# A change to a kernel

A Trainium2 kernel in raw Bass. Each change is traced through the code before it is run; then its result is given, and at the end why.

## The inputs

From the reference program:

~~~python
D_MODEL = 1024
BATCH = 1
SEQ = 512
DEPTH = 1
HEAD_DIM = 64
N_ATTN_HEADS = 8
ATTN_WIDTH = N_ATTN_HEADS * HEAD_DIM
N_RWKV_HEADS = 8
RWKV_WIDTH = N_RWKV_HEADS * HEAD_DIM
MIX_WIDTH = ATTN_WIDTH + RWKV_WIDTH
RWKV_DECAY_LORA = 32
RWKV_AAA_LORA = 32
RWKV_GATE_LORA = 96
RWKV_SHIFT_WIDTH = 3 * RWKV_WIDTH + RWKV_DECAY_LORA + RWKV_AAA_LORA + RWKV_GATE_LORA
IN_PROJ_WIDTH = 3 * ATTN_WIDTH + RWKV_SHIFT_WIDTH
RWKV_DECAY_SCALE = math.exp(-0.5)
RWKV_GN_EPS = HEAD_DIM * 1e-5
MOBA_BLOCK = 256
MOBA_TOPK = 3
MOBA_QCHUNK = 32
N_EXPERTS = 32
TOP_K = 4
D_EXPERT = D_MODEL
SWIGLU_LIMIT = 7.0
SWIGLU_ALPHA = 1.702
MOE_BLOCK = 256
NORM_EPS = 1e-6
NEG_INF = -1e30
kernel_name = "hymba_moba_rwkv7_gptoss_moe_block"
_drawn_inputs = setup_inputs
def setup_inputs(seed: int = 0) -> dict:
    key = jax.random.key(seed)
    ks = jax.random.split(key, 32)
    L, D, E, F = DEPTH, D_MODEL, N_EXPERTS, D_EXPERT
    nrm = lambda k, shape, s: jax.random.normal(k, shape, jnp.float32) * s
    return {
        "x": nrm(ks[0], (BATCH, SEQ, D), 1.0),
        "norm_mix_g": 1.0 + nrm(ks[1], (L, D), 0.05),
        "w_in": nrm(ks[2], (L, D, IN_PROJ_WIDTH), D ** -0.5),
        "attn_norm_g": 1.0 + nrm(ks[3], (L, ATTN_WIDTH), 0.05),
        "rwkv_mu": jax.random.uniform(ks[4], (L, RWKV_SHIFT_WIDTH), jnp.float32),
        "rwkv_w0": nrm(ks[5], (L, RWKV_WIDTH), 0.5),
        "rwkv_w2": nrm(ks[6], (L, RWKV_DECAY_LORA, RWKV_WIDTH), 0.1),
        "rwkv_a0": nrm(ks[7], (L, RWKV_WIDTH), 0.1),
        "rwkv_a2": nrm(ks[8], (L, RWKV_AAA_LORA, RWKV_WIDTH), 0.1),
        "rwkv_g2": nrm(ks[9], (L, RWKV_GATE_LORA, RWKV_WIDTH), RWKV_GATE_LORA ** -0.5),
        "rwkv_k_k": 0.85 + nrm(ks[10], (L, RWKV_WIDTH), 0.05),
        "rwkv_k_a": 1.0 + nrm(ks[11], (L, RWKV_WIDTH), 0.05),
        "rwkv_r_k": nrm(ks[12], (L, N_RWKV_HEADS, HEAD_DIM), 0.1),
        "rwkv_ln_g": 1.0 + nrm(ks[13], (L, RWKV_WIDTH), 0.05),
        "rwkv_ln_b": nrm(ks[14], (L, RWKV_WIDTH), 0.01),
        "w_out": nrm(ks[15], (L, MIX_WIDTH, D), MIX_WIDTH ** -0.5),
        "norm_ffn_g": 1.0 + nrm(ks[16], (L, D), 0.05),
        "w_router": nrm(ks[17], (L, D, E), D ** -0.5),
        "b_router": nrm(ks[18], (L, E), 0.01),
        "moe_w_gate": nrm(ks[19], (L, E, D, F), D ** -0.5),
        "moe_b_gate": nrm(ks[20], (L, E, F), 0.01),
        "moe_w_up": nrm(ks[21], (L, E, D, F), D ** -0.5),
        "moe_b_up": nrm(ks[22], (L, E, F), 0.01),
        "moe_w_down": nrm(ks[23], (L, E, F, D), F ** -0.5),
        "moe_b_down": nrm(ks[24], (L, E, D), 0.01),
        "norm_final_g": 1.0 + nrm(ks[25], (D,), 0.05),
    }
def setup_inputs(seed=0):
    import zlib
    import numpy as np
    out = dict(_drawn_inputs(seed))
    spreads = {}
    factors = {'rwkv_k_k': 15.085,
     'rwkv_ln_b': 5.495,
     'b_router': 2.725,
     'moe_b_gate': 8.0,
     'moe_b_up': 22.06,
     'moe_b_down': 8.0}
    for name, (base, spread) in spreads.items():
        noise = np.random.default_rng([zlib.crc32(name.encode()), seed]).standard_normal(out[name].shape)
        drawn = base * np.exp(spread * noise) if base else spread * noise
        out[name] = __import__('jax').numpy.asarray(drawn.astype(out[name].dtype))
    for name, factor in factors.items():
        out[name] = (out[name] * factor).astype(out[name].dtype)
    return out
~~~

## The kernel

This version passes the check below. Parts that the changes do not touch are left out, as marked.

~~~python
import math
from contextlib import ExitStack
import concourse.bass as bass
from concourse import mybir
def hymba_block(nc, t_in, out):
    F32, F32R, BF16 = mybir.dt.float32, mybir.dt.float32r, mybir.dt.bfloat16
    I32, U32 = mybir.dt.int32, mybir.dt.uint32
    ALU = mybir.AluOpType
    ACT = mybir.ActivationFunctionType
    AXX = mybir.AxisListType.X
    ds = bass.ds
    P = 128
    D, SEQ, HD = 1024, 512, 64
    TT = SEQ // P
    KT = D // P
    HP = 4
    CH = 64
    NE, TOPK = 32, 4
# ... lines 19 to 33 left out
    x_d = t_in["x"][0]
    w_in_v = t_in["w_in"][0].rearrange("(p k) n -> p k n", k=KT)
    w_out_v = t_in["w_out"][0].rearrange("(c p) n -> p c n", p=P)
    wg_v = t_in["moe_w_gate"].rearrange("l e (p k) f -> (l e) p (k f)", k=KT)
    wu_v = t_in["moe_w_up"].rearrange("l e (p k) f -> (l e) p (k f)", k=KT)
    wd_v = t_in["moe_w_down"].rearrange("l e (p k) f -> (l e) p (k f)", k=KT)
    ctx = ExitStack()
    def sb(name, shape, dt=F32, scope=None):
        return (scope or ctx).enter_context(nc.sbuf_tensor(name, shape, dt))
    with ctx:
        pair = [ctx.enter_context(nc.psum_tensor(f"banks{2 * i}_{2 * i + 1}", [P, 1024], F32)) for i in range(4)]
        bank = [pair[i // 2][:, (i % 2) * 512:(i % 2) * 512 + 512] for i in range(8)]
        H = sb("residual", [P, TT, D])
# ... lines 47 to 94 left out
        xs = sb("x_scaled", [P, 2, D], scope=pre)
# ... lines 96 to 128 left out
        RSt = sb("r_tile", [P, 2, HP, P], scope=l_scope)
        BP = sb("bonus_product", [P, HP, P], scope=l_scope)
        Bt = sb("b_rows", [P, 2, 8, CH], scope=l_scope)
        T1 = Bt[:, :, :, :].rearrange("p b h d -> p b (h d)")
        Kt = sb("k_rows", [P, 2, 8, CH], scope=l_scope)
        Vt = sb("v_rows", [P, 2, 8, CH], scope=l_scope)
        AZ = sb("a_z0_rows", [P, 2, 8, 2, CH], scope=l_scope)
        TKm = sb("TK_T", [P, 8, CH], scope=l_scope)
        RBm = sb("RB_T", [P, 2, 8, CH], scope=l_scope)
        RKm = sb("RK_T", [P, 2, 8, CH], scope=l_scope)
        UZ = sb("u_z_rows", [P, 2, 8, CH], scope=l_scope)
        R2 = sb("r2_T", [P, HP, P], scope=l_scope)
        ST = sb("state_T", [P, 2, HP, CH], scope=l_scope)
        l_scope.close()
        AsT, Xi, XiT = (H[:, k, :].rearrange("p (b h t) -> p b h t", b=2, h=8) for k in range(3))
        Pm = H[:, 3, 0:512].rearrange("p (h t) -> p h t", h=8)
        MTm = H[:, 3, 512:1024].rearrange("p (c h t) -> p c h t", c=2, h=HP)
        r_scope.close()
        o_scope = ExitStack()
        G = sb("gate_T", [P, HP, 512], scope=o_scope)
        U2 = sb("gn_sq", [P, HP, 512], scope=o_scope)
        NRT1 = sb("gn_inverse_T", [8, 512], scope=o_scope)
        g_ffn = sb("norm_ffn_g", [P, D], scope=o_scope)
        mxh = sb("mix_hi", [P, 8, 512], F32R, scope=o_scope)
        mxl = sb("mix_lo", [P, 8, 512], F32R, scope=o_scope)
        X2T = sb("xn2_T", [P, KT, 512], scope=o_scope)
        LG = sb("logits", [P, TT, NE], scope=o_scope)
        top8 = sb("top8", [P, TT, 8], scope=o_scope)
        idx8 = sb("idx8", [P, TT, 8], U32, scope=o_scope)
        idx8f = sb("idx8f", [P, TT, 8], scope=o_scope)
        OH = sb("onehot", [P, TT, TOPK, NE], scope=o_scope)
        MB = sb("member", [P, TT, NE], BF16, scope=o_scope)
        gsum = sb("gate_sum", [P, TT], scope=o_scope)
        ntop = sb("neg_top", [P, TT], scope=o_scope)
        rgs = sb("gate_rsum", [P, TT], scope=o_scope)
        o_scope.close()
        pre.close()
        BG = sb("gate_bias_rows", [P, D])
        BU = sb("up_bias_rows", [P, D])
        raw2 = sb("expert_w_raw", [P, NRAW2, C])
        whi2 = sb("expert_w_hi", [P, NHL2, C], F32R)
        xn_scope = ExitStack()
        sb("before_xn2", [P, NHL2 - TT, C], scope=xn_scope)
        XN2 = sb("xn2", [P, TT, D], scope=xn_scope)
        xn_scope.close()
        wlo2 = sb("expert_w_lo", [P, NHL2, C], F32R)
        rt = ExitStack()
        sb("before_tables", [P, 5, D], scope=rt)
        nbv = sb("blocks_parts", [P, 4, NE], scope=rt)
        nbl = sb("blocks_of_expert", [P, NE], scope=rt)
        bend = sb("block_end", [P, NE], scope=rt)
        bst = sb("slot_start", [P, NE], scope=rt)
        rank = sb("slot_of_expert", [P, TT, NE], scope=rt)
        dtmp = sb("dest_parts", [P, TT, TOPK, NE], scope=rt)
        gtmp = sb("gate_part", [P, TT, NE], scope=rt)
        dest = sb("dest", [P, TT * TOPK], scope=rt)
        destb = sb("dest_block", [P, TT * TOPK], scope=rt)
        destr = sb("dest_row", [P, TT * TOPK], scope=rt)
        dcmp = sb("dest_cmp", [P, TT * TOPK, NBT], scope=rt)
        ohR = sb("onehot_row", [P, TT * TOPK, P], BF16, scope=rt)
        rhsv = sb("pair_value", [P, 3, TT * TOPK, NBT], BF16, scope=rt)
        ecmp = sb("expert_cmp", [NBT, NE], scope=rt)
        bef = sb("block_expert_f", [NBT, 1], scope=rt)
        slotv = sb("slot_value", [P, 2, NBT], scope=rt)
        skipv = sb("slot_skip", [P, NBT], scope=rt)
        rt.close()
        mo = ctx.enter_context(ExitStack())
        XB = sb("x_block", [P, D], scope=mo)
        xbh = sb("x_block_T_hi", [P, KT, P], F32R, scope=mo)
        xbl = sb("x_block_T_lo", [P, KT, P], F32R, scope=mo)
        hbh = sb("h_block_T_hi", [P, KT, P], F32R, scope=mo)
        hbl = sb("h_block_T_lo", [P, KT, P], F32R, scope=mo)
        now_x = sb("gather_rows", [P, 1], I32, scope=mo)
        now_y = sb("scatter_rows", [P, 1], I32, scope=mo)
        SG = sb("gate_swish", [P, D], scope=mo)
        bd4 = sb("down_bias_rows", [P, D], scope=mo)
        gmapT = sb("gate_of_expert_T", [P, P], scope=mo)
        UP = sb("up_act", [P, D], scope=mo)
        HB = sb("h_block", [P, D], scope=mo)
        YB = sb("y_block", [P, D], scope=mo)
# ... lines 209 to 214 stand in the diff
        def S(name):
            if name not in sems:
                sems[name] = ctx.enter_context(nc.semaphore(name))
            return sems[name]
        class Chain:
            def __init__(self, eng, name):
                self.eng, self.sem, self.base, self.n = eng, S(name), 0, 0
            def link(self, ins):
                self.n += 1
                ins.then_inc(self.sem, 1)
                self.eng.wait_ge(self.sem, self.base + self.n)
        hi_done, lo_done, w_used = S("hi_done"), S("lo_done"), S("weights_used")
        class Ring:
            def __init__(self, raw_, hi_, lo_, nraw, nhl, start, before, per=1):
                self.raw, self.hi, self.lo, self.nraw, self.nhl = raw_, hi_, lo_, nraw, nhl
                self.per = per
                self.landed = [S(f"weights_in_{i}") for i in range(nraw // per)]
                self.start = start
                self.before = before
            def load(self, sp, n, k, src, view=None):
                if not isinstance(n, int) or n >= self.start + self.nraw:
                    sp.wait_ge(lo_done, n - (self.nraw - self.per))
                at = k % self.nraw
                dst = self.raw[:, at:at + self.per, :].rearrange("p c n -> p (c n)")
                sp.dma_start(dst if view is None else view(dst), src).then_inc(self.landed[at // self.per], 16)
            def make_hi(self, act, n, k, turn, width=C):
                at = k % self.nraw // self.per
                act.wait_ge(self.landed[at], 16 * (turn + 1 + self.before[at]))
                if not isinstance(n, int) or n >= self.start + self.nhl:
                    act.wait_ge(w_used, n - (self.nhl - 1))
                act.activation(self.hi[:, k % self.nhl, 0:width], self.raw[:, k % self.nraw, 0:width], ACT.Copy)\
                    .then_inc(hi_done, 1)
            def make_lo(self, dve, n, k, width=C):
                dve.wait_ge(hi_done, n + 1)
                dve.tensor_tensor(self.lo[:, k % self.nhl, 0:width], self.raw[:, k % self.nraw, 0:width],
                                  self.hi[:, k % self.nhl, 0:width].bitcast(F32), ALU.subtract).then_inc(lo_done, 1)
        ring = Ring(raw, whi, wlo, NRAW, NHL, 0, [0] * NRAW)
        PAIR = 2
        xring = Ring(raw2, whi2, wlo2, NRAW2, NHL2, MOE0, [len(range(i, MOE0, NRAW)) for i in range(NRAW2 // PAIR)], PAIR)
        LORA = 6
        IN_GROUPS = (0, 1, 2, LORA, 4, 5, 3)
        CHUNKS = [(g, q) for g in IN_GROUPS for q in range(2 if g == LORA else 4)]
        EVICTED = {2: 0, LORA: 4, 4: 6, 5: 10, 3: 14}
        SLOT0 = 8
        SLOTS = IN_CH - SLOT0
        def in_width(n):
            return 4 * 160 if CHUNKS[n][0] == LORA else C
        def ends_group(n):
            return n < IN_CH and CHUNKS[n][1] == (1 if CHUNKS[n][0] == LORA else 3)
        def mu_column(g, c):
            return 12 + c if g == LORA else 4 * (g - 3) + c
        def shifted(g, c):
            return XL[0:(64, 96)[c], c, :] if g == LORA else (RX, KX, VX)[g - 3][:, c, :]
        def in_bank(g, c):
            return bank[c][0:(64, 96)[c], :] if g == LORA else bank[c]
        def shifts_before(g):
            return EVICTED[g] - 4
        def parts_before(g):
            return {2: 0, LORA: 3, 4: 4, 5: 7, 3: 10}[g]
        UP0 = 16
        def base_of(i):
            return i * PER + (MOE0 + UP0 - PER)
        def slot_turn(i, k):
            return i * (PER // NRAW2) + ((UP0 + k) // NRAW2 - PER // NRAW2)
        def hi_range(act, a, b):
            for n in range(a, b):
                ring.make_hi(act, n, n, n // NRAW, in_width(n) if n < IN_CH else C)
        def lo_range(dve, a, b):
            for n in range(a, b):
                ring.make_lo(dve, n, n, in_width(n) if n < IN_CH else C)
        def three(pe, o, wh, wl, xh, xl, start, stop, w_moving, preset=False):
            for t, (w, x) in enumerate(((wh, xh), (wh, xl), (wl, xh))):
                lhs, rhs = (x, w) if w_moving else (w, x)
                last = pe.matmul(o, lhs, rhs, start=start and t == 0, stop=stop and t == 2, skip_group_check=preset)
            return last
        def bc(ap, shape, axis):
            return ap.unsqueeze(axis).to_broadcast(shape)
        eye8 = bc(eye_c[:, :], [P, 8, CH], 1)
        IS, IV, FB = (0, 1), (2, 3), (4, 5, 6, 7)
        def heads(b):
            return bank[b].rearrange("p (h d) -> p h d", d=CH)
        def pairs_of(b):
            return bank[b].rearrange("p (h t) -> p h t", t=P)
        def two_banks(b, x):
            return pair[b // 2][:, :].rearrange("p (j x h t) -> p x h j t", j=2, x=2, h=HP)[:, x]
        def by_pair(ap):
            return ap.rearrange("p (h j) t -> p h j t", j=2)
        def tiles(ap, tt):
            return ap[:, :, ds(tt * P, P)]
        def tile_chunks(ap, tt):
            return ap.rearrange("p h (c t) -> p h c t", t=CH)[:, :, ds(tt * 2, 2), :]
# ... lines 306 to 313 stand in the diff
                sp.dma_start(H[:, tt, :], x_d[tt * P:(tt + 1) * P, :]).then_inc(S("x_in"), 16)
            for n in range(IN_CH):
                g, q = CHUNKS[n]
                if g != LORA:
                    ring.load(sp, n, n, w_in_v[:, 2 * q:2 * q + 2, 512 * g:512 * g + 512],
                               lambda r: r.rearrange("p (k n) -> p k n", k=2))
                else:
                    ring.load(sp, n, n, w_in_v[:, 4 * q:4 * q + 4, 3072:3232],
                               lambda r: r[:, 0:640].rearrange("p (k n) -> p k n", k=4))
            for c in range(OUT_CH):
                ring.load(sp, IN_CH + c, IN_CH + c, w_out_v[:, c, :])
            sp.wait_ge(S("state_written"), 2 * TT + 1)
            sp.wait_ge(S("rwkv_out"), TT + 1)
            for tt in range(TT):
                sp.dma_start(H[:, tt, :], x_d[tt * P:(tt + 1) * P, :]).then_inc(S("x_in"), 16)
            sp.dma_start(g_ffn[:, :], t_in["norm_ffn_g"][0].partition_broadcast(P)).then_inc(S("g_ffn_in"), 16)
            def first_loads(a, b):
                for c in range(a, b, PAIR):
                    xring.load(sp, MOE0 + c, c, (wg_v if c < 8 else wu_v)[0, :, (c % 8) * C:(c % 8 + PAIR) * C])
            def store_xn2(tt):
                sp.wait_ge(S("xn2_ok"), tt + 1)
# ... lines 335 to 342 stand in the diff
            first_loads(4, 8)
            store_xn2(3)
            first_loads(8, 12)
            def chunk_src(w, e, c):
                return w[ds(e, 1), :, c * C:(c + PAIR) * C].rearrange("o p n -> (o p) n")
            for c in range(12, 16, PAIR):
                xring.load(sp, MOE0 + c, c, wu_v[0, :, (c % 8) * C:(c % 8 + PAIR) * C])
            sp.wait_ge(S("tables_ok"), 1)
            nb = sp.value_load(n_blk[0:1, 0:1], min_val=NE, max_val=NB - 1)
            last_blk = sp.value_load(n_blk[0:1, 1:2], min_val=NE - 1, max_val=NB - 2)
            def expert(j):
                return sp.value_load(blk_exp[0:1, ds(j, 1)], min_val=0, max_val=NE - 1)
            def loads(i, k0, w, e):
                for c in range(0, 8, PAIR):
# ... lines 357 to 367 stand in the diff
            sp.dma_start(g_fin[:, :], t_in["norm_final_g"].partition_broadcast(P)).then_inc(S("late_params_in"), 16)
            for q in range(4):
                sp.dma_start(bd4[32 * q:32 * q + 32, :], t_in["moe_b_down"][0]).then_inc(S("late_params_in"), 16)
            with sp.Fori(0, NE - 2) as it:
                block_loads(it + 2)
            with sp.If(nb > NE):
                with sp.Fori(0, NB - 1 - NE) as it:
                    i = it + NE
                    with sp.If(i < nb):
                        block_loads(i)
            loads(nb, 0, wd_v, expert(last_blk))
            sp.wait_ge(S("y_stored"), nb * 16)
            for tt in range(TT):
                rows = y_d[tt * P * TOPK:(tt + 1) * P * TOPK, :].rearrange("(p k) d -> p k d", k=TOPK)
                for f in range(2):
                    landed = S(f"y_pairs_in{tt}{f}")
                    if tt < 3:
                        sp.dma_start(raw2[:, 4 * tt + 2 * f:4 * tt + 2 * f + 2, :], rows[:, 2 * f:2 * f + 2, :])\
                            .then_inc(landed, 16)
                    else:
                        for k in (2 * f, 2 * f + 1):
                            sp.dma_start(YG[tt][k], rows[:, k, :]).then_inc(landed, 16)
            for tt in range(TT):
                for f in range(2):
                    fs = slice(512 * f, 512 * f + 512)
                    sp.wait_ge(S("final_ok"), 2 * tt + f + 1)
                    sp.dma_start(out[0, tt * P:(tt + 1) * P, fs], H[:, tt, fs]).then_inc(S("out_stored"), 16)
            sp.wait_ge(S("out_stored"), 32 * TT)
            sp.wait_ge(S("xn2_stored"), 16 * TT)
        @block.gpsimd
        def _(pool):
            ch = Chain(pool, "pool_chain")
            pool.memset(par_rows[:, :], 0.0).then_inc(S("param_rows_zero"), 1)
            def keep(buf, view, pattern, base, cm, op, fill=0.0):
                ch.link(pool.affine_select(out=view, in_=view, compare_op=op, fill=fill, base=base,
                                           pattern=pattern, channel_multiplier=cm))
            ch.link(pool.memset(ident[:, :], 0.0))
            keep(ident, ident[:, :], [[-1, P]], 0, 1, ALU.not_equal, 1.0)
            pool.memset(neghalf[:, :], -0.5).then_inc(S("ident_ok"), 1)
            ch.link(pool.memset(head_ones[:, :], 0.0))
            ch.link(pool.memset(head_ones[0:64, 0:64], 1.0))
            ch.link(pool.memset(head_ones[64:128, 64:128], 1.0))
            ch.link(pool.memset(mask_su[:, :], 1.0))
            ch.link(pool.memset(mask_iu[:, :], 1.0))
            ch.link(pool.memset(eye_c[:, :], 0.0))
            for c in range(2):
                r = slice(64 * c, 64 * c + 64)
                keep(mask_su, mask_su[r, :], [[1, CH]], 0, -1, ALU.is_gt)
                keep(mask_iu, mask_iu[r, :], [[1, CH]], 0, -1, ALU.is_ge)
                keep(eye_c, eye_c[r, :], [[-1, CH]], 0, 1, ALU.not_equal, 1.0)
            pool.wait_ge(S("ms_ok"), 1)
            pool.tensor_tensor(rms[:, 0:4], ss[:, 0:4], neghalf[:, :].to_broadcast([P, 4]), ALU.pow)\
                .then_inc(S("rms_ok"), 1)
            ch.link(pool.memset(lvl[:, :, :], 1.0))
            ch.link(pool.memset(lvl0T[:, :], 1.0))
            for c in range(2):
                r = slice(64 * c, 64 * c + 64)
                for l in range(6):
                    b = 1 << l
                    v = lvl[r, l, :].rearrange("p (q h r) -> p q h r", h=2, r=b)
                    keep(lvl, v, [[-2 * b, CH // (2 * b)], [-1000, 2], [0, b]], -b, 1, ALU.is_ge)
                    keep(lvl, v, [[2 * b, CH // (2 * b)], [0, 2], [0, b]], 2 * b - 1, -1, ALU.is_ge)
                keep(lvl0T, lvl0T[r, :].rearrange("p (q h) -> p q h", h=2), [[-2, CH // 2], [-1000, 2]], 1000, 1,
                     ALU.is_equal)
            ch.link(pool.iota(dist[:, :], [[1, 512]], base=-384, channel_multiplier=-1,
                              allow_small_or_imprecise_dtypes=True))
            keep(dist, dist[:, :], [[-1, 512]], 384, 1, ALU.is_ge, -1.0e30)
            ch.link(pool.memset(SCM[:, :], 1.0))
            pool.memset(SCM[:, :].rearrange("p (c t) -> p c t", t=CH + 1)[:, :, 0:1], 0.0)
            pool.memset(onesf[:, :], 1.0)
            ch.link(pool.memset(sel_T[:, :], 1.0))
            keep(sel_T, sel_T[:, :], [[1, 512]], 0, -HD, ALU.is_ge)
            keep(sel_T, sel_T[:, :], [[-1, 512]], HD - 1, HD, ALU.is_ge)
            pool.memset(ones_b[:, :], 1.0)
            pool.iota(iota32[:, :], [[1, NE]], base=0, channel_multiplier=0, allow_small_or_imprecise_dtypes=True)
            pool.iota(iotaB[:, :], [[1, NBT]], base=0, channel_multiplier=0, allow_small_or_imprecise_dtypes=True)
            pool.iota(iotaP[:, :], [[0, 16]], base=0, channel_multiplier=1, allow_small_or_imprecise_dtypes=True)
            pool.iota(iotaR[:, :], [[1, P]], base=0, channel_multiplier=0, allow_small_or_imprecise_dtypes=True)
            pool.iota(pair_ids[:, 0, :], [[0, 16]], base=0, channel_multiplier=4, allow_small_or_imprecise_dtypes=True)
            pool.iota(pair_ids[:, 1, :], [[512, 4], [0, 4]], base=0, channel_multiplier=0,
                      allow_small_or_imprecise_dtypes=True)
            ch.link(pool.iota(pair_ids[:, 2, :], [[0, 4], [1, 4]], base=1, channel_multiplier=0,
                              allow_small_or_imprecise_dtypes=True))
            ch.link(pool.memset(triu[:, :], 1.0))
            keep(triu, triu[:, :], [[1, P]], 0, -1, ALU.is_gt)
            pool.sem_inc(S("consts_ok"), 1)
            def head_rms(qt):
                pool.wait_ge(S("att_ms"), 2 * qt + 2)
                pool.tensor_tensor(hrs[:, qt, :], hss[:, qt, :], neghalf[:, :].to_broadcast([P, 8]), ALU.pow)\
                    .then_inc(S("att_rms"), 1)
            head_rms(0)
            head_rms(1)
            pool.wait_ge(S("norm_in"), 1)
            pool.tensor_tensor(NR[:, :], NV[:, :], neghalf[:, :].to_broadcast([P, 8 * TT]), ALU.pow)\
                .then_inc(S("norm_inv"), 1)
            pool.memset(SIG[:, :, :, 0:1], 0.0).then_inc(S("sig_zero"), 1)
            head_rms(2)
            for h in range(HP):
                pool.wait_ge(S("sig_ok"), HP + h + 1)
                pool.wait_ge(S("kk_ok"), h + 1)
                ch.link(pool.tensor_scalar(T1[:, h % 2, :], AV[:, h, :], par[:, KA_ + h:KA_ + h + 1],
                                           one_m_ka[:, h:h + 1], ALU.mult, ALU.add))
                ch.link(pool.tensor_tensor(KX[:, h, :], KX[:, h, :], T1[:, h % 2, :], ALU.mult))
            pool.memset(ST[:, :, :, :], 0.0).then_inc(S("state_written"), 1)
            RKP = par[:, RK_:RK_ + HP]
            def stage_keys(n):
                pool.wait_ge(S("exp_ok"), 2 * n + 2)
                if n >= 1:
                    pool.wait_ge(S("products_ps"), 3 * n)
                pool.tensor_tensor(KSt[:, :, :].rearrange("p h (c t) -> p h c t", t=CH), tile_chunks(KX[:, :, :], n),
                                   EI[:, :, :, :], ALU.mult).then_inc(S("kr_tile"), 1)
            def stage_r(n):
                if n >= 2:
                    pool.wait_ge(S("r2_ok"), n - 1)
                pool.tensor_tensor(RSt[:, n % 2].rearrange("p h (c t) -> p h c t", t=CH), tile_chunks(RX[:, :, :], n),
                                   E01[:, :, :, 1:CH + 1], ALU.mult).then_inc(S("kr_tile"), 1)
            def stage_bonus(n):
                if n >= 1:
                    pool.wait_ge(S("bonus_ps"), n)
                ch.link(pool.tensor_tensor(BP[:, :, :], tiles(RX[:, :, :], n), tiles(KX[:, :, :], n), ALU.mult))
                pool.tensor_tensor(BP[:, :, :], BP[:, :, :], bc(RKP, [P, HP, P], 2), ALU.mult)\
                    .then_inc(S("bonus_prod"), 1)
            for n in range(TT):
                stage_keys(n)
                stage_r(n)
                if n == 0:
                    head_rms(3)
                stage_bonus(n)
            for h in range(HP):
                pool.wait_ge(S("gn_sq"), h + 1)
                pool.wait_ge(S("gate_out"), h + 1)
                pool.tensor_tensor(RX[:, h, :], RX[:, h, :], G[:, h, :], ALU.mult).then_inc(S("gn_scaled"), 1)
            for tt in range(TT):
                pool.wait_ge(S("ms_ok"), tt + 2)
                pool.tensor_tensor(rms[:, 4 + tt:5 + tt], ss[:, 4 + tt:5 + tt], neghalf[:, :], ALU.pow)\
                    .then_inc(S("rms_ok"), 1)
            last_x, last_y = pool.to_reg(SEQ - 1), pool.to_reg(SEQ * TOPK - 1)
# ... lines 505 to 510 stand in the diff
                part = gm if k == 0 else gtmp[:, :, :]
                ch.link(pool.tensor_tensor(part, OH[:, :, k, :], bc(gates[:, :, k], [P, TT, NE], 2), ALU.mult))
                if k:
                    ch.link(pool.tensor_tensor(gm, gm, gtmp[:, :, :], ALU.add))
            pool.wait_ge(S("slots_ok"), 1)
            ic = Chain(pool, "pool_chain")
            def gather(j, links):
                if isinstance(j, int) and j < 2:
                    rows = idx_x[:, j:j + 1]
                else:
                    rows = now_x[:, :]
                    ic.base, ic.n = links + ch.n, 0
                    ic.link(pool.tensor_copy(rows, idx_x[:, ds(j, 1)]))
                    pool.sem_inc(S("index_ready"), 1)
                pool.indirect_dma_start(
                    out=XB[:, :], out_offset=None, in_=xn2_d,
                    in_offset=bass.IndirectOffsetOnAxis(ap=rows.bitcast(U32), axis=0),
                    bounds_check=last_x, oob_is_err=False).then_inc(S("xb_in"), 16)
            def scatter(j, links, rows_ready):
                ic.base, ic.n = links + ch.n, 0
                ic.link(pool.tensor_copy(now_y[:, :], idx_y[:, ds(j, 1)]))
                pool.wait_ge(S("y_act"), rows_ready)
                pool.sem_inc(S("index_ready"), 1)
                pool.indirect_dma_start(
                    out=y_d, out_offset=bass.IndirectOffsetOnAxis(ap=now_y[:, :].bitcast(U32), axis=0),
                    in_=YB[:, :], in_offset=None,
                    bounds_check=last_y, oob_is_err=False).then_inc(S("y_stored"), 16)
            gather(0, 0)
            pool.wait_ge(S("tables_ok"), 1)
            nb = pool.value_load(n_blk[0:1, 0:1], min_val=NE, max_val=NB - 1)
            last_blk = pool.value_load(n_blk[0:1, 1:2], min_val=NE - 1, max_val=NB - 2)
            pool.wait_ge(S("xT_ps"), 1)
            gather(1, 0)
            def block_pool(i):
# ... lines 545 to 550 stand in the diff
                    pool.wait_ge(S("y_stored"), i * 16 - 16)
                pool.sem_inc(S("y_free"), 1)
            block_pool(1)
            with pool.Fori(0, NE - 2) as it:
                block_pool(it + 2)
            with pool.If(nb > NE):
                with pool.Fori(0, NB - 1 - NE) as it:
                    i = it + NE
                    with pool.If(i < nb):
                        block_pool(i)
            scatter(last_blk - 1, nb * 2 - 3, last_blk)
            pool.wait_ge(S("y_stored"), last_blk * 16)
            pool.sem_inc(S("y_free"), 1)
            scatter(last_blk, nb * 2 - 2, nb)
            pool.wait_ge(S("y_stored"), nb * 16)
            pool.wait_ge(S("xb_in"), nb * 16 + 16)
            pool.sem_inc(S("index_ready"), 1)
            tc = Chain(pool, "pool_tail_chain")
            for tt in range(TT):
                pool.wait_ge(S("squares_ok"), tt + 6)
                v = ss[:, 8 + tt:9 + tt]
                tc.link(pool.tensor_scalar(v, v, 1.0 / D, EPS, ALU.mult, ALU.add))
                pool.tensor_tensor(rms[:, 8 + tt:9 + tt], v, neghalf[:, :], ALU.pow).then_inc(S("rms_ok"), 1)
        def split_hi(act, dst, ready, done):
            act.wait_ge(*ready)
            for b in range(2):
                ins = act.activation(dst[:, 4 * b:4 * b + 4, :].rearrange("p k t -> p (k t)"), bank[6 + b], ACT.Copy)
            ins.then_inc(done, 1)
        def xT_hi(act, j):
            dst = hbh if isinstance(j, int) and j == 0 else xbh
            split_hi(act, dst, (S("xT_ps"), j + 1), S("xT_hi"))
        def hT_hi(act, j):
            split_hi(act, hbh, (S("hT_ps"), j + 1), S("hT_hi"))
        def y_act(act, w_count, free):
            act.wait_ge(w_used, w_count)
            act.wait_ge(S("y_free"), free)
            act.activation(YB[:, :], pair[2][:, :], ACT.Copy).then_inc(S("y_act"), 1)
        def swish(act, i, w_count):
            act.wait_ge(w_used, w_count)
            if not (isinstance(i, int) and i == 0):
# ... lines 591 to 602 stand in the diff
        def block_act(act, i):
            def hi(a, b):
                for k in range(a, b):
                    xring.make_hi(act, base_of(i) + k, UP0 + k, slot_turn(i, k))
            gate_bias(act, i)
            hi(0, 5)
            if not isinstance(i, int):
                y_act(act, base_of(i), i - 1)
            hi(5, 8)
            hT_hi(act, i - 1)
            up_bias(act, i)
            hi(8, 14)
            swish(act, i, base_of(i) + 8)
            hi(14, 22)
            xT_hi(act, i + 1)
            hi(22, 24)
        @block.scalar
        def _(act):
            act.dma_start(g_mix[:, :], t_in["norm_mix_g"][0].rearrange("(p k) -> p k", k=KT)).then_inc(S("params_in"), 16)
            act.wait_ge(S("x_in"), 64)
            for tt in range(TT):
                ins = act.activation(pair[tt][:, :], H[:, tt, :], ACT.Square, accum_out=ss[:, tt:tt + 1])
            ins.then_inc(S("squares_ok"), 1)
            act.dma_start(w2a2[0:32, :], t_in["rwkv_w2"][0]).then_inc(S("params_in"), 16)
            act.dma_start(w2a2[32:64, :], t_in["rwkv_a2"][0]).then_inc(S("params_in"), 16)
            act.dma_start(g2[:, :], t_in["rwkv_g2"][0]).then_inc(S("params_in"), 16)
            act.dma_start(w_rout[:, :, :], t_in["w_router"][0].rearrange("(p k) e -> p k e", k=KT))\
                .then_inc(S("params_in"), 16)
            act.dma_start(b_rout[:, :], t_in["b_router"][0].partition_broadcast(P)).then_inc(S("params_in"), 16)
            act.wait_ge(S("param_rows_zero"), 1)
            mu = t_in["rwkv_mu"][0]
            act.dma_start(par_rows[MU:MU + 12, :], mu[0:1536].rearrange("(r c) -> r c", c=P)).then_inc(S("params_in"), 16)
            act.dma_start(par_rows[MU + 12:MU + 13, 0:64], mu[1536:1600].unsqueeze(0)).then_inc(S("params_in"), 16)
            act.dma_start(par_rows[MU + 13:MU + 14, 0:96], mu[1600:1696].unsqueeze(0)).then_inc(S("params_in"), 16)
            for row, name in ((W0, "rwkv_w0"), (A0, "rwkv_a0"), (KK_, "rwkv_k_k"), (KA_, "rwkv_k_a"),
                              (LNG, "rwkv_ln_g"), (LNB, "rwkv_ln_b"), (ATG, "attn_norm_g")):
                act.dma_start(par_rows[row:row + 4, :], t_in[name][0].rearrange("(r c) -> r c", c=P))\
                    .then_inc(S("params_in"), 16)
            act.dma_start(par_rows[RK_:RK_ + 4, :], t_in["rwkv_r_k"][0].rearrange("(r a) c -> r (a c)", a=2))\
                .then_inc(S("params_in"), 16)
            hi_range(act, 0, 4)
            act.wait_ge(S("params_in"), 16 * NPAR)
            act.wait_ge(S("xT_first"), TT)
            for k in range(KT):
                act.activation(xnh[:, k, :], bank[k], ACT.Copy, scale=g_mix[:, k:k + 1]).then_inc(S("xnh_ok"), 1)
            hi_range(act, 4, 8)
            act.wait_ge(w_used, 4)
            for c in range(4):
                ins = act.activation(QT[:, c, :], bank[c], ACT.Copy, scale=HD ** -0.5)
            ins.then_inc(S("qv_out"), 1)
            hi_range(act, 8, SLOT0 + 3)
            def evict(n, c):
                g = CHUNKS[n][0]
                if c == (1 if g == LORA else 3):
                    act.wait_ge(w_used, n + 1)
                else:
                    act.wait_ge(S("group_ps"), parts_before(g) + c + 1)
                if g == 2:
                    act.activation(VA[:, c, :], bank[c], ACT.Copy).then_inc(S("qv_out"), 1)
                else:
                    i = mu_column(g, c)
                    rows = in_bank(g, c).shape[0]
                    act.activation(shifted(g, c), in_bank(g, c), ACT.Copy, scale=one_m_mu[0:rows, i:i + 1])\
                        .then_inc(S("unshifted_ok"), 1)
            def probs(u):
                nk = (u // 4 + 1) * P
                act.wait_ge(S("scores_ok"), u + 1)
                for j in range(2):
                    ins = act.activation(PR[:, j, 0:nk], SC[:, j, 0:nk], ACT.Exp, bias=nmax[:, 2 * u + j:2 * u + j + 1],
                                         accum_out=rsum[:, 2 * u + j:2 * u + j + 1])
                ins.then_inc(S("probs_ok"), 1)
            def probs_T(v, j):
                nk = (v // 4 + 1) * P
                act.wait_ge(S("probsT_ps"), 2 * v + j + 1)
                if v >= 1:
                    act.wait_ge(S("att_pv"), v)
                act.activation(PRT[:, j, 0:nk], bank[6][:, 0:nk], ACT.Copy).then_inc(S("probsT_ok"), 1)
            def kk_squares(a, b):
                act.wait_ge(S("shifted_ok"), 6)
                for h in range(a, b):
# ... lines 683 to 730 left out
            def front_rows(n):
                for k, rows in enumerate((Bt, Kt, Vt)):
                    act.wait_ge(S("rows_ps"), 4 * n + k + 2)
                    act.activation(rows[:, n % 2], heads(FB[k + 1]), ACT.Copy).then_inc(S("bkv_rows"), 1)
# ... lines 735 to 822 left out
            gate_bias(act, 0)
# ... lines 824 to 827 left out
            up_bias(act, 0)
# ... lines 829 to 861 left out
        def xT_lo(dve, j):
            lo, hi = (hbl, hbh) if isinstance(j, int) and j == 0 else (xbl, xbh)
# ... lines 864 to 874 left out
        def block_dve(dve, i):
            first = isinstance(i, int)
# ... lines 877 to 892 left out
        def _(dve):
            ch = Chain(dve, "dve_chain")
            dve.wait_ge(S("squares_ok"), 1)
            dve.tensor_scalar(ss[:, 0:4], ss[:, 0:4], 1.0 / D, EPS, ALU.mult, ALU.add).then_inc(S("ms_ok"), 1)
# ... lines 897 to 1138 left out
            dve.sem_inc(S("norm_inv"), 1)
# ... lines 1140 to 1160 left out
            def normed(tt):
                v = ss[:, 4 + tt:5 + tt]
                dve.wait_ge(S("squares_ok"), tt + 2)
                dve.tensor_scalar(v, v, 1.0 / D, EPS, ALU.mult, ALU.add).then_inc(S("ms_ok"), 1)
# ... lines 1165 to 1210 left out
            dve.sem_inc(S("gates_ok"), 1)
# ... lines 1212 to 1247 left out
            dve.sem_inc(S("slots_ok"), 1)
# ... lines 1249 to 1300 left out
        def _(pe):
# ... lines 1302 to 1759 left out
            pe.wait_ge(S("gate_bias"), 1)
# ... lines 1761 to 1766 left out
            pe.wait_ge(S("up_bias"), 1)
# ... lines 1768 to 1772 left out
            def block_pe(i):
                base = base_of(i)
                pe.wait_ge(S("gate_bias"), i + 1)
# ... lines 1776 to 1781 left out
                pe.wait_ge(S("up_bias"), i + 1)
                for c in range(8):
                    chunk(base + (8 + c), UP0 + 8 + c, pair[1], xbh, xbl, c)
                if not isinstance(i, int):
# ... lines 1786 to 1812 left out
            for tt, p in enumerate((0, 1, 3, 2)):
                if p == 2:
                    pe.wait_ge(S("y_act"), nb)
                rows = slice(32 * tt, 32 * tt + 32)
                for f in range(2):
                    last = pe.matmul(pair[p][:, 512 * f:512 * f + 512], gmapT[rows, :], bd4[rows, 512 * f:512 * f + 512],
                                     start=True, stop=True)
                last.then_inc(S("down_bias_ps"), 1)
_INS = ["x", "norm_mix_g", "w_in", "attn_norm_g", "rwkv_mu", "rwkv_w0", "rwkv_w2", "rwkv_a0", "rwkv_a2", "rwkv_g2",
        "rwkv_k_k", "rwkv_k_a", "rwkv_r_k", "rwkv_ln_g", "rwkv_ln_b", "w_out", "norm_ffn_g", "w_router", "b_router",
        "moe_w_gate", "moe_b_gate", "moe_w_up", "moe_b_up", "moe_w_down", "moe_b_down", "norm_final_g"]
# ... lines 1824 to 1838 left out
~~~

## The check

Each version is built for the chip and then run in the instruction-level simulator with its race detector on. The run must end, and the outputs must be finite and agree with the reference within bounds. A version can fail by a data race, a semaphore race, a deadlock, NaN or inf, wrong values, a read of memory that it has not written, or a refusal by the build. The simulator fills memory that was never written with NaN and refuses most reads of bytes that still belong to an earlier tile.

## Change 1, to the kernel above

~~~diff
--- before.py
+++ after.py
@@ -209,6 +209,9 @@
         YG = [[raw2[:, 4 * tt + k, :] for k in range(TOPK)] for tt in range(3)] + \
             [[buf[:, :] for buf in (SG, UP, HB, XB)]]
         g_fin = sb("norm_final_g", [P, D], scope=mo)
+        sb("before_bias_row", [P, 3856], scope=mo)
+        bias_two = sb("bias_rows_one", [33, D], scope=mo)
+        bias_row = (bias_two[0:1, :], bias_two[32:33, :])
         xn2_d = nc.dram_tensor("xn2_rows", (SEQ, D), F32, kind="Internal").ap()
         y_d = nc.dram_tensor("y_pair_rows", (SEQ * TOPK, D), F32, kind="Internal").ap()
         sems = {}
@@ -306,8 +309,8 @@
         def of_level(ap, l, which):
             return ap.rearrange("p h (q w r) -> p h q w r", w=2, r=1 << l)[:, :, :, which, :]
         block = ctx.enter_context(nc.Block())
-        def bias_rows(name, e):
-            return t_in[name][0][ds(e, 1), :].rearrange("o d -> (o d)").partition_broadcast(P)
+        def bias_of(name, e):
+            return t_in[name][0][ds(e, 1), :]
         @block.sync
         def _(sp):
             for tt in range(TT):
@@ -335,8 +338,8 @@
                 sp.dma_start(xn2_d[tt * P:(tt + 1) * P, :], XN2[:, tt, :]).then_inc(S("xn2_stored"), 16)
             sp.wait_ge(lo_done, MOE0)
             first_loads(0, 4)
-            sp.dma_start(BG[:, :], bias_rows("moe_b_gate", 0)).then_inc(S("gate_bias_in"), 16)
-            sp.dma_start(BU[:, :], bias_rows("moe_b_up", 0)).then_inc(S("up_bias_in"), 16)
+            sp.dma_start(bias_row[0], bias_of("moe_b_gate", 0)).then_inc(S("gate_bias_in"), 16)
+            sp.dma_start(bias_row[1], bias_of("moe_b_up", 0)).then_inc(S("up_bias_in"), 16)
             for tt in range(3):
                 store_xn2(tt)
             sp.wait_ge(w_used, MOE0)
@@ -357,11 +360,11 @@
                     xring.load(sp, base_of(i) + (k0 + c), UP0 + k0 + c, chunk_src(w, e, c))
             def block_loads(i):
                 e = expert(i)
-                sp.wait_ge(S("gate_bias"), i)
-                sp.dma_start(BG[:, :], bias_rows("moe_b_gate", e)).then_inc(S("gate_bias_in"), 16)
+                sp.wait_ge(S("bias_spread"), i * 2 - 1)
+                sp.dma_start(bias_row[0], bias_of("moe_b_gate", e)).then_inc(S("gate_bias_in"), 16)
                 loads(i, 0, wg_v, e)
-                sp.wait_ge(S("up_bias"), i)
-                sp.dma_start(BU[:, :], bias_rows("moe_b_up", e)).then_inc(S("up_bias_in"), 16)
+                sp.wait_ge(S("bias_spread"), i * 2)
+                sp.dma_start(bias_row[1], bias_of("moe_b_up", e)).then_inc(S("up_bias_in"), 16)
                 loads(i, 8, wu_v, e)
                 loads(i, 16, wd_v, expert(i - 1))
             block_loads(1)
@@ -505,6 +508,16 @@
             pool.wait_ge(S("xn2_stored"), 16 * TT)
             pool.wait_ge(S("x2T_ps"), TT)
             ch.link(pool.memset(XB[:, :], 0.0))
+            def spread_bias(i):
+                for which, rows, name in ((0, BG, "gate_bias"), (1, BU, "up_bias")):
+                    pool.wait_ge(S(name + "_in"), i * 16 + 16)
+                    if not (isinstance(i, int) and i == 0):
+                        pool.wait_ge(S(name), i)
+                    pool.sem_inc(S("index_ready"), 1)
+                    pool.partition_broadcast(rows[:, :], bias_row[which], channels=P).then_inc(S("bias_spread"), 1)
+                    pool.wait_ge(S("bias_spread"), i * 2 + which + 1)
+                    pool.sem_inc(S("index_ready"), 1)
+            spread_bias(0)
             pool.wait_ge(S("gates_ok"), 1)
             gm = gmap[:, :].rearrange("p (t e) -> p t e", e=NE)
             for k in range(TOPK):
@@ -545,6 +558,7 @@
                 first = isinstance(i, int)
                 pool.wait_ge(S("xT_ps"), i + 1)
                 gather(i + 1, 0 if first else i * 2 - 3)
+                spread_bias(i)
                 if not first:
                     scatter(i - 2, i * 2 - 2, i - 1)
                 if not first:
@@ -591,12 +605,12 @@
                 act.wait_ge(S("h_ok"), i)
             act.activation(SG[:, :], pair[0][:, :], ACT.Gelu_apprx_sigmoid).then_inc(S("swish_ok"), 1)
         def gate_bias(act, i):
-            act.wait_ge(S("gate_bias_in"), i * 16 + 16)
+            act.wait_ge(S("bias_spread"), i * 2 + 1)
             if not (isinstance(i, int) and i == 0):
                 act.wait_ge(S("swish_ok"), i)
             act.activation(pair[0][:, :], BG[:, :], ACT.Copy).then_inc(S("gate_bias"), 1)
         def up_bias(act, i):
-            act.wait_ge(S("up_bias_in"), i * 16 + 16)
+            act.wait_ge(S("bias_spread"), i * 2 + 2)
             if not (isinstance(i, int) and i == 0):
                 act.wait_ge(S("up_ok"), i)
             act.activation(pair[1][:, :], BU[:, :], ACT.Identity, bias=onesf[:, 0:1]).then_inc(S("up_bias"), 1)
~~~

### Trace

1. The hunks, in order.
 - Allocation: inside `mo`, after `g_fin`, a pad `[P, 3856]` and `bias_two` `[33, D]` are added. `bias_row` is its partitions 0 and 32.
 - `bias_rows` (a DRAM partition broadcast) becomes `bias_of` (one `[1, D]` row).
 - SP, expert 0: the two DMAs now target `bias_row[0]` and `bias_row[1]`. `gate_bias_in` and `up_bias_in` keep their +16.
 - SP `block_loads(i)`: the guards become `bias_spread >= 2i-1` and `>= 2i`.
 - Pool setup: `spread_bias` is defined, and `spread_bias(0)` runs after the XB memset.
 - `block_pool(i)`: `spread_bias(i)` goes between the gather and the scatter.
 - ACT: `gate_bias` and `up_bias` wait on `bias_spread >= 2i+1` and `>= 2i+2`.

2. Space. `bias_two` costs 4096 bytes on every partition and the pad 3856*4 = 15424, so 19520 more at the end of `mo`. `NRAW2`, `NHL2`, `NBT` and the persistent tensors are left out, so no total can be formed. A build refusal stays possible but nothing printed shows it.

3. Does the early DMA into `bias_two` hit live bytes? It is issued after `sp.wait_ge(lo_done, MOE0)`, while router tables and `o_scope` tensors may be live.
 First the `rt` tables. They start 5*D words after `wlo2`, which is where `XB`, `xbh`, `xbl`, `hbh`, `hbl` end. Their parts not depending on `NBT` are about 512+128*3+512+2048+512+192+4096+128+4 = 8388 bytes, plus 172*NBT. From the same point `mo` has two index columns, SG, bd4, gmapT, UP, HB, YB and g_fin: 4096*6+512+8 = 25096, then the pad, so 40520 bytes before `bias_two`. The tables would have to reach NBT near 187 to touch it; `NBT` is left out, but `slotv` and `skipv` belong to block slots for 2048 pairs over 32 experts, and `ecmp` has `NBT` partitions, so NBT <= 128. That gives at most 30404 bytes, below 40520. The tables are clear.

4. The same question for `o_scope` (G, U2, mxh, mxl, X2T, LG, OH) and `pre`. Their base against `BG` depends on lines 47 to 94, and the row's on `NRAW2` and `NHL2`. The deciding lines are left out. The pad moves the row 15424 bytes beyond `g_fin`, away from lower addresses; no printed line shows an overlap.

5. Who writes BG and BU before ACT reads them? `spread_bias(0)` waits `gate_bias_in >= 16`, broadcasts, incs `bias_spread` to 1, waits for 1, then waits `up_bias_in >= 16` and brings it to 2. ACT block 0 waits 1 and 2. The full 16 means the row has landed, so RAW on the row is closed, and the completion increment closes RAW on BG. The write of BG is later than before, after `x2T_ps >= TT` and `xn2_stored >= 64`, so older data under BG is no more exposed.

6. Counts. i=1: SP waits `bias_spread >= 1` (gate spread of 0 is done) and reloads row 0; pool waits `gate_bias_in >= 32` and `gate_bias >= 1` (ACT's read of BG for block 0), writes BG, reaches 3; ACT waits 3. Up: SP waits 2, pool waits `up_bias_in >= 32` and `up_bias >= 1`, reaches 4; ACT waits 4. i=17: SP 33 and 34, pool ends at 35 and 36, ACT waits 35 and 36. Last i = nb-1: `block_loads` and `block_pool` both cover 1 to nb-1, so the last values are 2nb-1 and 2nb. Every WAR on a row or on BG/BU has a wait.
 Only Pool increments `bias_spread`, one at a time, each after the previous wait. Each bias DMA is issued after the previous one on its semaphore was consumed, so increments of two flights cannot mix.

7. Can it lock at the start? Pool already waits `xn2_stored >= 64`. SP issues both bias DMAs before `store_xn2(0)`, so `spread_bias(0)` needs nothing new from SP. ACT's `gate_bias(act, 0)` now depends on `x2T_ps >= TT`; it stands after lines 735 to 822, whose content is left out. The call follows the front part in program order and is followed only by the `up_bias` of block 0. No cycle is visible.

8. Can it lock in steady state? Pool block i passes `xT_ps >= i+1`, gathers i+1, then needs the up row of block i. SP issues that after the gate loads of i, whose last wait is n=base(i)+6 against `lo_done >= n-(NRAW2-PAIR)`. `YG` uses raw2 slots 0 to 11, so NRAW2 >= 12; with 12 that is `lo_done >= base(i)-4`, conversions of block i-1 up to k=19 (the count includes k=0). ACT block i-1 makes `hi(14, 22)`, before its `xT_hi(act, i)`. It needs `y_free >= i-2` and `bias_spread >= 2i`, both from pool block i-1. The pool's scatter(i-2) waits `y_act >= i-1`, given by ACT block i, which first needs gate spread i. That spread precedes the scatter in pool order. SP's gate DMA of i sits behind `loads(i-1, 16)`, last wait about base(i-1)+12, met by ACT block i-1 after its up bias. For i=2, y_act #1 in ACT block 2 waits `y_free >= 1`, incremented by block_pool(1). The chain runs forward only.

9. Do the Pool chains keep their numbers? `spread_bias` links nothing on `ch` or `ic`; `ic.base = links + ch.n` is unchanged. `index_ready` gains increments; among printed lines nothing waits on it.
 Pool neighbours: the gather's tensor_copy is waited through `ic.link` before the broadcast. The gather DMA writes XB, disjoint from BG. The Q7 cores are not a barrier for each other, per the Trainium skill's GPSIMD engine page, so a cross-core reader needs a semaphore wait: the row comes from a DMA that was waited, and each broadcast is waited before the next Pool instruction. That hazard is closed.

10. Operand legality. `partition_broadcast` is a Pool instruction with SBUF source and destination; no PSUM is involved, so the PSUM ban is not touched. The source of the up bias starts at partition 32, core 2's slice, the gate source at partition 0. Whether this instruction accepts a source off partition 0, or needs a loaded library, the Trainium skill does not say. If it took partition 0 regardless, BU would hold the gate bias and values would be wrong. The printed operand names `bias_two[32:33, :]`, a quadrant start, matching `[1, D]`.

11. Values. A copied fp32 row equals the old DMA broadcast; `up_bias` still adds `onesf`. PE still waits on `gate_bias` and `up_bias`.

12. Weighing. No unordered pair, miscount or cycle follows from printed lines. Open risks, in order: the partition-32 source of the broadcast (wrong values or a refusal), the unseen space total, and overlap of `bias_two` with unseen early tensors. The riskiest new access is Pool's rewrite of BG against ACT's read, closed by `pool.wait_ge(S(name), i)`. The forecast is a pass, held with moderate confidence.

Verdict before the run: it passes the check (chance of passing: 66 in 100).

### Result

The version failed with a data race.

~~~text
RaceCondition: Serialization hazard (Pool instruction with Q7 core 2 reading SBUF partitions 32-47 then Pool instruction with Q7 core 0 reading SBUF partitions 32-47): the earlier instruction completes at semaphore $157 >= 48 and engine Pool has only waited for $157 >= 32 when the current instruction issues; two Q7 cores both reading, or both writing, the same 16 SBUF partitions at the same time can corrupt data and hang the Pool engine (seen on trn2 hardware). Make the Pool engine wait for the earlier instruction's completion before it issues the current one.
Earlier instruction:
I-875 :  PL DMACopy out=[dt.float32@x_block_set:[[1024, 128], [1, 1024]]] in=[dt.float32@xn2_rows_set:[[1024, 512], [1, 1024]], dt.uint32@gather_rows_set:[[1, 128], [1, 1]], R[Pool_val_511_815]] queue=qPoolDynamic mode=Copy oob_is_err=False cce_op=AluOpType.bypass single_packet=False ant_dge_precooked=False  update:S[xb_in]+=16
Current instruction:
I-885 :  PL PartitionBroadcast out=[dt.float32@up_bias_rows_set:[[1024, 128], [1, 1024]]] in=[dt.float32@bias_rows_one_set+32768:[[1024, 1], [1, 1024]]] isa_opcode=240 verify=True op_name=PartitionBroadcast _channels=128  update:S[bias_spread]++1
~~~

## Trying a fix

The message sets two reads of partitions 32-47 side by side. I-875 is the gather in `block_pool(1)`: Q7 core 2 reads the indices `now_x` there, finishing at `xb_in` >= 48, while Pool knows only 32. I-885 is the up broadcast; cores are counted from its operand's start partition, 32, so core 0 reads those partitions. The change placed `spread_bias(i)` right behind `gather(i + 1, ...)`; its waits cover the bias DMA, ACT's read and earlier broadcasts, never the gather. The gate row starts at partition 0, where core 0 meets only itself. Pool must wait for gathers 0 to i+1: 16 * (i + 2) = `i * 16 + 32`. Moving the row to partition 0 of `bias_two` would need 4096 more bytes. `spread_bias(0)` precedes every gather, and each scatter is waited on `y_stored` before the next spread.

~~~diff
--- before.py
+++ after.py
@@ -559,4 +559,5 @@
                 pool.wait_ge(S("xT_ps"), i + 1)
                 gather(i + 1, 0 if first else i * 2 - 3)
+                pool.wait_ge(S("xb_in"), i * 16 + 32)
                 spread_bias(i)
                 if not first:
~~~

For i=1 the wait is `xb_in` >= 48, exactly the count in the message, and each later block adds 16. The gather is already issued and needs nothing further from Pool, so the wait closes no cycle, and the next increment of `xb_in` is issued only after it. No space, chain count or value changes. What remains is a second fault hidden behind the first, such as one in the left-out lines or in the tail; that risk is moderate to small. Chance of passing: 83 in 100.

The patched version passed the check.

The run confirms that ordering the broadcasts after the gather cures the fault; the patched version was not run on a chip. The wait also holds back the gate broadcast, which did not need it, so that overlap is given up. The same wait placed between the two broadcasts, and skipped for block 0, would order only the up broadcast. Starting both rows at partition 0 of `bias_two` would also remove the fault; whether the pad `[P, 3856]` could give up the 4096 bytes for that depends on left-out lines.

## Why change 1 failed

The rule that decides: two Q7 cores must not read the same 16 partitions at once, even though neither writes. It comes from the check's own message and is real on trn2, so a chip is exposed to corruption or a hang.

Before the change, `bias_rows` was broadcast by a DMA that SP issued, so no Pool compute instruction with an operand starting off partition 0 stood behind the gather.

The trace in hindsight. Step 10 went wrong: "The source of the up bias starts at partition 32, core 2's slice". It applied the start-0 map to an operand starting at 32, where core 0 is the reader. It asked whether the instruction accepts such a source, but not which core reads it.

Step 9 had already ended with "That hazard is closed". It checked that the row's data had landed and that each broadcast was waited, assuming that a conflict takes a writer and a reader. It treated the gather as a write to XB and ignored its index read. The two neighbouring calls and the missing `xb_in` wait were printed; the patched version adds that wait and keeps the source at partition 32.

Step 7's "followed only by the `up_bias` of block 0" is also unsupported, since further ACT lines exist between and after those calls. Step 8's "both from pool block i-1" is wrong for one of the two, without effect on the result: `block_pool` increments `y_free` once per block from block 1, so `y_free >= i-2` already comes from pool block i-2. Step 12 ranked the partition-32 source first, but for a wrong value or a refusal. Its "No unordered pair, miscount or cycle follows from printed lines" is false, and the riskiest new access was the up broadcast's read, not Pool's rewrite of BG. The space and table arithmetic of steps 2 and 3 recounts correctly.

To carry over. When a Pool instruction gets an operand starting off partition 0, work out which core reads or writes each group of 16 partitions from that start. Compare it with every Pool instruction that can be in flight together with it, an indirect DMA's index read included; two readers, or two writers, on different cores also conflict.
